# A change to a kernel

A Trainium2 kernel in raw Bass. Each change is traced through the code before it is run; then its result is given, and at the end why.

## The inputs

From the reference program:

~~~python
D_MODEL = 2048
BATCH = 1
SEQ = 256
DEPTH = 1
GRID_W = 64
CTX_LEN = 256
NA_HEADS = 8
NA_HEAD_DIM = 128
NA_WIDTH = NA_HEADS * NA_HEAD_DIM
NA_WIN_ROWS = 8
NA_WIN_COLS = 16
DIFF_HEADS = 8
DIFF_HEAD_DIM = 64
DIFF_V_DIM = 2 * DIFF_HEAD_DIM
DIFF_QK_WIDTH = DIFF_HEADS * 2 * DIFF_HEAD_DIM
DIFF_V_WIDTH = DIFF_HEADS * DIFF_V_DIM
N_QKV = 3 * NA_WIDTH + 2 * DIFF_QK_WIDTH + DIFF_V_WIDTH
N_GATE = 2 * D_MODEL
D_FF = 5632
CONV_WIDTH = 3
Q_BLOCK = 128
ROPE_BASE = 10000.0
EPS = 1e-6
kernel_name = "hybrid_natten_diffattn_convffn_dit_block"
_drawn_inputs = setup_inputs
def setup_inputs(seed: int = 0) -> dict:
    key = jax.random.key(seed)
    ks = jax.random.split(key, 24)
    f = jnp.float32
    nrm = lambda k, shp, s: jax.random.normal(k, shp, f) * s
    return {
        "x": nrm(ks[0], (BATCH, SEQ, D_MODEL), 1.0),
        "c": nrm(ks[1], (BATCH, D_MODEL), 1.0),
        "ctx": nrm(ks[2], (BATCH, CTX_LEN, D_MODEL), 1.0),
        "c_ctx": nrm(ks[3], (D_MODEL,), 1.0),
        "ada_w": nrm(ks[4], (DEPTH, D_MODEL, 6 * D_MODEL), 0.5 * D_MODEL ** -0.5),
        "ada_b": nrm(ks[5], (DEPTH, 6 * D_MODEL), 0.02),
        "norm1_g": 1.0 + nrm(ks[6], (DEPTH, D_MODEL), 0.05),
        "w_in": nrm(ks[7], (DEPTH, D_MODEL, N_QKV + N_GATE), D_MODEL ** -0.5),
        "na_rpb": nrm(ks[8], (DEPTH, NA_HEADS, 2 * NA_WIN_ROWS - 1, 2 * NA_WIN_COLS - 1), 0.1),
        "diff_lambda": nrm(ks[9], (DEPTH, 4, DIFF_HEAD_DIM), 0.1),
        "diff_norm_g": 1.0 + nrm(ks[10], (DEPTH, DIFF_V_DIM), 0.05),
        "w_branch_a": nrm(ks[11], (DEPTH, NA_WIDTH, D_MODEL), NA_WIDTH ** -0.5),
        "w_branch_b": nrm(ks[12], (DEPTH, DIFF_V_WIDTH, D_MODEL), DIFF_V_WIDTH ** -0.5),
        "w_out": nrm(ks[13], (DEPTH, D_MODEL, D_MODEL), D_MODEL ** -0.5),
        "norm2_g": 1.0 + nrm(ks[14], (DEPTH, D_MODEL), 0.05),
        "ffn_w_up": nrm(ks[15], (DEPTH, D_MODEL, 2 * D_FF), D_MODEL ** -0.5),
        "ffn_conv_w": nrm(ks[16], (DEPTH, CONV_WIDTH, 2 * D_FF), CONV_WIDTH ** -0.5),
        "ffn_conv_b": nrm(ks[17], (DEPTH, 2 * D_FF), 0.02),
        "ffn_w_down": nrm(ks[18], (DEPTH, D_FF, D_MODEL), D_FF ** -0.5),
        "final_norm_g": 1.0 + nrm(ks[19], (D_MODEL,), 0.05),
    }
def setup_inputs(seed=0):
    import zlib
    import numpy as np
    out = dict(_drawn_inputs(seed))
    spreads = {}
    factors = {'norm1_g': 8.0,
     'na_rpb': 8.0,
     'diff_lambda': 8.0,
     'diff_norm_g': 7.314,
     'norm2_g': 3.541,
     'ffn_conv_b': 8.0}
    for name, (base, spread) in spreads.items():
        noise = np.random.default_rng([zlib.crc32(name.encode()), seed]).standard_normal(out[name].shape)
        drawn = base * np.exp(spread * noise) if base else spread * noise
        out[name] = __import__('jax').numpy.asarray(drawn.astype(out[name].dtype))
    for name, factor in factors.items():
        out[name] = (out[name] * factor).astype(out[name].dtype)
    return out
~~~

## The kernel

This version passes the check below. Parts that the changes do not touch are left out, as marked.

~~~python
import math
from contextlib import ExitStack
import numpy as np
import concourse.bass as bass
from concourse import mybir
F32 = mybir.dt.float32
F32R = mybir.dt.float32r
ACT = mybir.ActivationFunctionType
ALU = mybir.AluOpType
AX = mybir.AxisListType
P = 128
D = 2048
SEQ = 256
GRID_W = 64
# ... lines 15 to 25 left out
MAP_DIM = 64
D_FF = 5632
TAPS = 3
EPS = 1e-6
# ... lines 30 to 33 left out
KC = D // P
TOK = SEQ // P
UNIT = 1024
GROUP = 512
TILES = GROUP // P
SLOTS = 8
SPLIT_SLOTS = 4
ADA_SLOTS = 4
FF_TILES = D_FF // P
FF_GROUPS = D_FF // GROUP
# ... lines 44 to 54 stand in the diff
QUARTERS = 4
SHARE = KC // QUARTERS
def head_units():
    units = [("ada", 0, kc) for kc in range(KC)]
    for q in range(1, QUARTERS):
        units += [("ada", q, kc) for kc in range(KC // 2)] + [("k", 2 * q - 2)]
        units += [("ada", q, kc) for kc in range(KC // 2, KC)] + [("k", 2 * q - 1)]
# ... lines 62 to 72 stand in the diff
C_IDENT, C_ROT, C_COS, C_SIN, C_MASK = 0, 128, 256, 512, 768
C_ALL = 832
V_C, V_CC, V_ADAB, V_N1, V_N2, V_CONV, V_CONVB, V_DNG = 0, 16, 32, 128, 144, 160, 424, 512
V_ALL = 513
def shape_constants():
# ... lines 78 to 93 left out
    col = np.arange(P) % GRID_W
# ... lines 95 to 98 left out
def block_program(nc, x, c, ctx, c_ctx, ada_w, ada_b, norm1_g, w_in, na_rpb, diff_lambda, diff_norm_g,
# ... lines 100 to 103 left out
    def place(name, at, shape, dtype=F32):
        return nc.alloc_sbuf_tensor_at(name, shape, dtype, offset=base + at)
    raw = place("raw", 0, [P, SLOTS, UNIT])
    w_hi = place("w_hi", 32 * kb, [P, SPLIT_SLOTS, UNIT], F32R)
    w_lo = place("w_lo", 48 * kb, [P, SPLIT_SLOTS, UNIT], F32R)
# ... lines 109 to 123 left out
    tokens = place("tokens", arena, [P, 2 * TOK, D])
# ... lines 125 to 132 left out
    g1_rows = place("g1_rows", arena + 32 * kb, [P, D])
    y = place("y", arena + 40 * kb, [P, TOK, GROUP])
    x2_normed = place("x2_normed", arena, [P, TOK, D])
    modulated2 = place("modulated2", arena + 16 * kb, [P, 4, 2, SEQ])
    hidden = place("hidden", arena, [P, FF_TILES, SEQ])
    att = 172 * kb
    aT = place("aT", att, [P, HEADS, SEQ])
# ... lines 140 to 146 stand in the diff
    scores = place("scores", tmp, [P, 3, 2 * SEQ])
    na_pT = place("na_pT", tmp + 6 * kb, [P, 2 * TOK, P])
    diff_e = place("diff_e", tmp, [P, 2, 2, 2 * SEQ])
    diff_sq = place("diff_sq", tmp, [P, HEADS * TOK, HD])
    bT = place("bT", tmp, [P, HEADS, SEQ])
    sig_a = place("sig_a", tmp, [P, TOK, GROUP])
    sig_b = place("sig_b", tmp + 4 * kb, [P, TOK, GROUP])
    f_hi = place("f_hi", tmp, [P, SPLIT_SLOTS, SEQ], F32R)
    f_lo = place("f_lo", tmp + 4 * kb, [P, SPLIT_SLOTS, SEQ], F32R)
    squares_out = place("squares_out", lat, [P, UNIT])
    final_tmp = place("final_tmp", con + 16 * kb, [P, TOK, D])
    at = 200 * kb
    def keep(name, shape, dtype=F32):
        nonlocal at
        t = place(name, at, shape, dtype)
        at += (4 * int(np.prod(shape[1:])) + 31) // 32 * 32
# ... lines 163 to 172 stand in the diff
    gain2 = keep("gain2", [P, KC])
    ones = keep("ones", [P, 1])
    rms1 = keep("rms1", [P, 2 * TOK])
    row_max = keep("row_max", [P, 3, 2])
    row_sum = keep("row_sum", [P, 3, 2])
    lam = keep("lam", [P, 2])
    warm = keep("warm", [P, 1])
    rms_o = keep("rms_o", [P, HEADS * TOK])
    dng = keep("dng", [P, 1])
    ssq2 = keep("ssq2", [P, TOK, 4])
# ... lines 183 to 190 left out
    ident = consts[:, C_IDENT:C_IDENT + P]
    rpb_pad = nc.dram_tensor("rpb_pad", [HEADS * RPB_ROWS, PAD_ROW], F32)
    ps = nc.alloc_psum_tensor("ps", [P, 8, GROUP], F32)
    with ExitStack() as es:
        def sem(name):
            return es.enter_context(nc.semaphore(name))
        def sems(name, n):
            return [sem(f"{name}{i}") for i in range(n)]
        raw_landed = sems("raw_landed", SLOTS)
        hi_ready = sems("hi_ready", SLOTS)
        lo_ready = sems("lo_ready", SLOTS)
        used = sems("used", SLOTS)
# ... lines 203 to 205 left out
        rows2_landed = sem("rows2_landed")
        tokens_landed = sem("tokens_landed")
        ctx_landed = sem("ctx_landed")
        vecs_turned = sem("vecs_turned")
        vecs_ready = sem("vecs_ready")
# ... lines 211 to 213 left out
        c_ready = sem("c_ready")
        lam_landed = sem("lam_landed")
        lam_step = sem("lam_step")
        lam_exp = sem("lam_exp")
        lam_ready = sem("lam_ready")
        squares1 = sem("squares1")
        rms1_step = sem("rms1_step")
# ... lines 221 to 233 stand in the diff
        mod_ready = sem("mod_ready")
        half_read = sem("half_read")
        kv_read = sem("kv_read")
        q_read = sem("q_read")
# ... lines 238 to 321 left out
        w_in_v = w_in[0].rearrange("(k p) n -> p k n", p=P)
# ... lines 323 to 341 left out
        def is_first(j):
            return isinstance(j, int) and j == 0
        @block.sync
        def _(sp):
            def load(j, s, src, parts=2):
                if not is_first(j):
                    sp.wait_ge(lo_ready[s], j)
                dst = raw[:, s, :].rearrange("p (a n) -> p a n", a=parts)
                sp.dma_start(dst, src).then_inc(raw_landed[s], 16)
# ... lines 351 to 371 stand in the diff
                cols = [g * GROUP + (col - GROUP) for col in (GATE_A, GATE_B, 0)]
                for n in range(2):
                    for s in range(SLOTS):
                        load(jobs[n], s, w_in_v[:, 2 * s:2 * s + 2, bass.ds(cols[n], GROUP)])
                col = cols[2]
                for s in range(SLOTS):
                    src = (pa_v, pb_v)[s // 4]
                    load(jobs[2], s, src[:, 2 * (s % 4):2 * (s % 4) + 2, bass.ds(col, GROUP)])
            with sp.Fori(1, D // GROUP + 1) as g:
                job, col = sp.snap(g + (JOB_OUT - 1)), g * GROUP - GROUP
# ... lines 382 to 389 left out
            with sp.Fori(1, FF_GROUPS) as g:
                job = sp.snap(g + (JOB_DOWN - 1))
                rows = [TILES * g + (t - TILES) for t in range(TILES)]
# ... lines 393 to 395 left out
            for s in range(SLOTS):
                row, half = FF_TILES - TILES + s % TILES, s // TILES
                load(JOB_DOWN + FF_GROUPS - 1, s, down_v[:, row:row + 1, UNIT * half:UNIT * (half + 1)], parts=1)
            for t, half, ready, count in ((0, 0, out_ready, 1), (0, 1, out_ready, 2), (1, 0, out1_ready, 1),
                                          (1, 1, out_ready, 3)):
                at = slice(half * UNIT, (half + 1) * UNIT)
                sp.wait_ge(ready, count)
                sp.dma_start(out[0, t * P:(t + 1) * P, at], final_tmp[:, t, at]).then_inc(out_stored, 16)
            sp.wait_ge(out_stored, 16 * 2 * TOK)
        @block.gpsimd
        def _(pool):
# ... lines 407 to 423 left out
            pool.wait_ge(mod1_ready, QUARTERS)
# ... lines 425 to 447 left out
            pool.dma_start(x2[:], x[0].rearrange("(t p) n -> p t n", p=P)).then_inc(x2_landed, 16)
            pool.wait_ge(used[7], JOB_OUT)
            pool.dma_start(final_rows[:], final_norm_g.rearrange("(a n) -> a n", a=1).to_broadcast([P, D]))\
                .then_inc(final_landed, 16)
# ... lines 452 to 458 stand in the diff
                    act.wait_ge(used[s + SPLIT_SLOTS], j)
                act.copy(w_hi[:, s % SPLIT_SLOTS, :], raw[:, s, :]).then_inc(hi_ready[s], 1)
            def warm_up(func):
                act.activation(warm[:], ones[:], func)
            def by_row(vector):
                return vector.rearrange("a (k p) -> (a k) p", p=P)
            act.dma_start(param_rows[0:96, 1, :], by_row(ada_b)).then_inc(rows2_landed, 16)
            act.dma_start(param_rows[96:96 + KC, 1, :], by_row(norm1_g)).then_inc(rows2_landed, 16)
            act.dma_start(param_rows[96 + KC:P, 1, :], by_row(norm2_g)).then_inc(rows2_landed, 16)
            for tap in range(TAPS):
                act.dma_start(param_rows[0:2 * FF_TILES, 2 + tap, :], by_row(ffn_conv_w[0, tap:tap + 1, :]))\
                    .then_inc(rows2_landed, 16)
            act.dma_start(param_rows[0:2 * FF_TILES, 5, :], by_row(ffn_conv_b)).then_inc(rows2_landed, 16)
            act.dma_start(param_rows[2 * FF_TILES:2 * FF_TILES + 1, 5, :], diff_norm_g).then_inc(rows2_landed, 16)
            act.wait_ge(ones_ready, 1)
# ... lines 474 to 482 stand in the diff
                act.activation(junk[:], tokens[:, t, :], ACT.Square, accum_out=rms1[:, t:t + 1]).then_inc(squares1, 1)
            def root1(st):
                act.wait_ge(rms1_step, 3 * st + 1)
                part = rms1[:, st * TOK:(st + 1) * TOK]
# ... lines 487 to 497 stand in the diff
                if kc >= 4:
                    act.wait_ge(hT_ready, kc - 3)
                for st in range(2):
                    act.activation(modulated[:, kc % 4, st, :], ps[:, turn_bank(kc), st * SEQ:(st + 1) * SEQ],
                                   ACT.Identity, bias=shift1[:, st, kc:kc + 1],
                                   scale=gain1[:, st, kc:kc + 1]).then_inc(modulated_ready, 1)
            def read_result(j):
                kind, col = PROJECTIONS[j - JOB_NA]
                g = (col // GROUP) % 2
                b = 4 * (j % 2)
                act.wait_ge(used[7], j + 1)
                if kind == "k":
                    act.copy(kT[:, TILES * g:TILES * (g + 1), :], ps[:, b:b + 4, :]).then_inc(kv_read, 1)
                elif kind == "v":
                    act.copy(v_sb[:, :, g * GROUP:(g + 1) * GROUP], ps[:, b:b + 4, :])\
# ... lines 513 to 557 stand in the diff
                        round_hi(j, s)
                    if s == 3:
                        read_result(j - 1)
            for s in range(SPLIT_SLOTS - 1):
                round_hi(JOB_DIFF, s)
# ... lines 563 to 579 left out
            for n in range(N):
# ... lines 581 to 587 left out
                act.copy(na_pT[:], ps[:, 6 + n % 2, :].rearrange("p (a b) -> p a b", a=4)).then_inc(na_pT_ready, 1)
            for j in range(JOB_DIFF, JOB_MERGE):
                for s in range(SLOTS):
# ... lines 591 to 594 left out
                    if s == 4 and j == JOB_MERGE - 1:
                        act.wait_ge(na_out, HEADS * TOK)
                        act.copy(aT_hi[:], aT[:]).then_inc(aT_hi_ready, 1)
# ... lines 598 to 611 left out
            for n in range(N):
# ... lines 613 to 619 left out
                if n >= 1:
                    act.wait_ge(df_summed, n)
                    act.copy(diff_o[:, n - 1, :], ps[:, 6 + (n - 1) % 2, 0:P]).then_inc(df_out, 1)
            act.wait_ge(df_summed, N)
            act.copy(diff_o[:, N - 1, :], ps[:, 6 + (N - 1) % 2, 0:P]).then_inc(df_out, 1)
# ... lines 625 to 627 left out
            act.activation(rms_o[:], rms_o[:], ACT.Sqrt).then_inc(o_step, 1)
# ... lines 629 to 636 left out
            act.copy(bT_hi[:], bT[:]).then_inc(bT_hi_ready, 1)
# ... lines 638 to 641 left out
            def merge_group(g, first):
# ... lines 643 to 647 left out
                for s in range(SLOTS):
                    if not first or s >= 2:
                        round_hi(j + 1, s)
                    if s == 3:
                        act.wait_ge(used[7], j + 1)
# ... lines 653 to 707 left out
            def conv_begin(n, b):
                act.wait_ge(used[7], n + JOB_UP + 1)
                if not is_first(n):
                    act.wait_ge(conv_done, n)
                act.copy(conv_in[:], ps[:, b:b + 4, 0:SEQ]).then_inc(up_half_read, 1)
            def conv_middle(n, tile, dst):
                act.wait_ge(up_read, n + 1)
                for t in range(TILES):
                    act.activation(dst[:, t, :], conv_in[:, t, :], ACT.Identity,
                                   bias=vecs[:, bass.ds(tile + (V_CONVB + t), 1)],
                                   scale=vecs[:, bass.ds(tile + (V_CONV + 88 + t), 1)]).then_inc(conv_mid, 1)
# ... lines 719 to 746 left out
            def f_high(i, t, first):
                if not first:
                    act.wait_ge(used[2 * t + 1], i + JOB_DOWN)
# ... lines 750 to 767 left out
            for half in range(2):
                for t in range(TOK):
                    if half or t:
                        act.wait_ge(squares3, TOK * half + t)
                    act.wait_ge(x3_ready, TOK * half + t + 1)
                    act.activation(squares_out[:], x2[:, t, half * UNIT:(half + 1) * UNIT], ACT.Square,
                                   accum_out=ssq3[:, t, half:half + 1]).then_inc(squares3, 1)
                    if half == 1:
                        act.wait_ge(rms3_step, 4 * t + 2)
                        act.activation(rms3[:, t:t + 1], rms3[:, t:t + 1], ACT.Sqrt).then_inc(rms3_step, 1)
            act.wait_ge(rms3_step, 8)
            act.wait_ge(x3_weighted, TOK)
            part = final_tmp[:, 1, 0:UNIT]
            act.mul(part, part, rms3[:, 1:2]).then_inc(out1_ready, 1)
        @block.vector
        def _(dve):
            def split_lo(j, s):
                dve.wait_ge(hi_ready[s], j + 1)
                dve.tensor_tensor(w_lo[:, s % SPLIT_SLOTS, :], raw[:, s, :], w_hi[:, s % SPLIT_SLOTS, :],
                                  ALU.subtract).then_inc(lo_ready[s], 1)
            steps = 0
            def step(ins):
                nonlocal steps
                steps += 1
# ... lines 792 to 798 stand in the diff
            dve.wait_ge(exp_c_ready, 1)
# ... lines 800 to 826 stand in the diff
            def split_modulated(kc):
                dve.wait_ge(modulated_ready, 2 * kc + 2)
                dve.tensor_copy(hT[:, :, 0, kc, :], modulated[:, kc % 4, :, :]).then_inc(hT_hi_ready, 1)
                dve.wait_ge(hT_hi_ready, kc + 1)
                dve.tensor_tensor(hT[:, :, 1, kc, :], modulated[:, kc % 4, :, :], hT[:, :, 0, kc, :],
                                  ALU.subtract).then_inc(hT_ready, 1)
            def ada_step(g, kc):
                slot, turns = kc // 2 % ADA_SLOTS, KC // 2 // ADA_SLOTS
                dve.wait_ge(ada_landed[slot], 16 * (turns * g + kc // 2 // ADA_SLOTS + 1))
                raw_columns = ada_raw[:, slot, kc % 2, :]
# ... lines 837 to 842 left out
                else:
                    dve.wait_ge(ada_summed, KC * g + kc)
                    dve.scalar_tensor_tensor(acc, raw_columns, silu_c[:, kc:kc + 1], acc,
                                             ALU.mult, ALU.add).then_inc(ada_summed, 1)
            def read_mod(j):
                groups = ada_groups(j - 1)
                if groups:
                    first, n = 4 * groups[0], 4 * len(groups)
                    dve.wait_ge(mod_summed, groups[-1] + 1)
                    dve.tensor_tensor(mod[:, first:first + n], ps[:, ada_bank(j), 0:n],
                                      vecs[:, V_ADAB + 2 * KC + first:V_ADAB + 2 * KC + first + n],
                                      ALU.add).then_inc(mod_ready, len(groups))
            def read_result(j):
                kind, col = PROJECTIONS[j - JOB_NA]
                if kind != "q":
                    return
                g = (col // GROUP) % 2
                b = 4 * (j % 2)
                q = qT[:, TILES * g:TILES * (g + 1), :]
                dve.wait_ge(half_read, g + 1 + (2 if j >= JOB_DIFF else 0))
                dve.tensor_tensor(q, q, ps[:, b:b + 4, SEQ:2 * SEQ], ALU.add).then_inc(q_read, 1)
            def ada_steps(j, s):
                steps = [(g, kc) for g in ada_groups(j) for kc in range(KC)]
# ... lines 866 to 871 stand in the diff
                                         lam_in[:, (2 * m + 1) * MAP_DIM:(2 * m + 2) * MAP_DIM], 1.0, 0.0,
                                         ALU.mult, ALU.add, lam[:, m:m + 1]).then_inc(lam_step, 1)
# ... lines 874 to 930 stand in the diff
                        read_mod(j)
                    if j > JOB_NA + 1 or s >= 2:
                        split_lo(j, s)
# ... lines 934 to 936 left out
            for s in range(SPLIT_SLOTS - 1):
                split_lo(JOB_DIFF, s)
# ... lines 939 to 968 left out
            for n in range(N):
                dve.wait_ge(na_exp, n + 1)
                dve.reciprocal(row_sum[:, n % 3, 0:1], row_sum[:, n % 3, 0:1]).then_inc(na_recip, 1)
# ... lines 972 to 981 left out
            def rope(n):
# ... lines 983 to 987 left out
                dve.tensor_tensor(rope_tmp[:, n % 2, :, :], ps[:, b, :].rearrange("p (a q) -> p a q", a=2), sin,
                                  ALU.mult).then_inc(rope_sin, 1)
                dve.tensor_tensor(x, x, cos, ALU.mult).then_inc(rope_cos, 1)
                dve.wait_ge(rope_sin, n + 1)
                dve.wait_ge(rope_cos, n + 1)
                dve.tensor_tensor(x, x, rope_tmp[:, n % 2, :, :], ALU.add).then_inc(roped, 1)
            for j in range(JOB_DIFF, JOB_MERGE):
                for s in range(SLOTS):
# ... lines 996 to 1004 left out
                    if j == JOB_MERGE - 1:
                        if s == 7:
                            dve.wait_ge(aT_hi_ready, 1)
                            dve.tensor_tensor(aT_lo[:], aT[:], aT_hi[:], ALU.subtract).then_inc(aT_ready, 1)
# ... lines 1009 to 1023 left out
            for n in range(N):
                dve.wait_ge(df_exp, 2 * n + 2)
                dve.reciprocal(row_sum[:, n % 3, :], row_sum[:, n % 3, :]).then_inc(df_recip, 1)
# ... lines 1027 to 1151 left out
            def conv_sides(n, tile, dst):
# ... lines 1153 to 1158 left out
                for t in range(TILES):
                    ins = dve.scalar_tensor_tensor(dst[:, t, 0:SEQ - 1], conv_in[:, t, 1:SEQ],
# ... lines 1161 to 1191 left out
            def down_job(i, first, last=False):
                for s in range(SLOTS):
                    split_lo(i + JOB_DOWN, s)
                    t = s if last else s // 2
                    if (last and s < TILES) or (not last and s % 2 == 0):
                        dve.wait_ge(f_hi_ready, TILES * i + t + 1)
                        dve.tensor_tensor(f_lo[:, t:t + 1, :], hidden[:, bass.ds(TILES * i + t, 1), :],
                                          f_hi[:, t:t + 1, :], ALU.subtract).then_inc(f_lo_ready, 1)
                    if first:
                        up_steps(FF_GROUPS - 1, s)
            def add_down(half):
                at = slice(half * UNIT, (half + 1) * UNIT)
                for t in range(TOK):
                    if half:
                        if t == 0:
                            dve.wait_ge(down_tile, 1)
                        else:
                            dve.wait_ge(used[7], JOB_DOWN + FF_GROUPS)
                    b = 4 * half + 2 * t
                    dve.tensor_tensor(final_tmp[:, t, at], ps[:, b:b + 2, :].rearrange("p a n -> p (a n)"),
                                      g2_rows[:, at], ALU.mult).then_inc(out3_gated, 1)
                    dve.wait_ge(out3_gated, 2 * half + t + 1)
                    dve.tensor_tensor(x2[:, t, at], x2[:, t, at], final_tmp[:, t, at], ALU.add)\
                        .then_inc(x3_ready, 1)
            def weigh(half, t):
                at = slice(half * UNIT, (half + 1) * UNIT)
                dve.wait_ge(x3_ready, TOK * half + t + 1)
# ... lines 1219 to 1225 left out
            dve.wait_ge(used[3], JOB_DOWN + FF_GROUPS)
# ... lines 1227 to 1231 left out
            for t in range(TOK):
                factor = rms3[:, t:t + 1]
                dve.wait_ge(squares3, TOK + t + 1)
                dve.tensor_reduce(factor, ssq3[:, t, :], AX.X, ALU.add).then_inc(rms3_step, 1)
                dve.wait_ge(rms3_step, 4 * t + 1)
                dve.tensor_scalar(factor, factor, 1.0 / D, EPS, ALU.mult, ALU.add).then_inc(rms3_step, 1)
                weigh(1, t)
                dve.wait_ge(rms3_step, 4 * t + 3)
                dve.reciprocal(factor, factor).then_inc(rms3_step, 1)
                dve.wait_ge(rms3_step, 4 * t + 4)
                dve.wait_ge(x3_weighted, TOK + t + 1)
                for half in ((0, 1), (1,))[t]:
                    part = final_tmp[:, t, half * UNIT:(half + 1) * UNIT]
                    dve.tensor_scalar(part, part, factor, None, ALU.mult).then_inc(out_ready, 1)
        @block.tensor
        def _(pe):
            def take(j, s):
                pe.wait_ge(lo_ready[s], j + 1)
            def row4(s):
                return s % SPLIT_SLOTS
            pe.wait_ge(ident_landed, 16)
# ... lines 1253 to 1267 stand in the diff
                    pe.wait_ge(normed1, 2 * TOK)
                if kc >= 2:
                    pe.wait_ge(modulated_ready, 2 * (kc - 1))
                if kc % SHARE == 1:
                    pe.wait_ge(mod1_ready, kc // SHARE + 1)
                for t in range(2 * TOK):
                    mm = pe.transpose(ps[:, turn_bank(kc), t * P:(t + 1) * P], tokens[:, t, kc * P:(kc + 1) * P],
                                      ident)
                mm.then_inc(tokens_turned, 1)
            def turn_mod(q):
                pe.wait_ge(mod_rows_ready, q + 1)
# ... lines 1279 to 1296 stand in the diff
                pe.matmul(o, w_hi[:, row4(slot), at], hT[:, :, 0, kc, :], start=(kc == 0), stop=False)
                pe.matmul(o, w_hi[:, row4(slot), at], hT[:, :, 1, kc, :], start=False, stop=False)
                return pe.matmul(o, w_lo[:, row4(slot), at], hT[:, :, 0, kc, :], start=False, stop=(kc == KC - 1))
            def unit_k(s, slot, t, b):
                for i in range(2):
                    mm = products_k(slot, t, b, 2 * s + i, i)
# ... lines 1303 to 1319 stand in the diff
                                turn_tokens(KC - 3)
# ... lines 1321 to 1337 stand in the diff
                            turn_mod(q)
                        if since == 4:
                            turn_tokens(kc + 1)
                        if since == 7:
                            turn_tokens(kc + 2)
                    elif q < QUARTERS - 1:
                        if since == 1:
                            turn_tokens(kc + 1)
                        if since == 5:
# ... lines 1347 to 1349 left out
            def sum_mod(g, j):
                b, col = ada_bank(j), TILES * ada_groups(j - 1).index(g)
# ... lines 1352 to 1388 left out
            def df_scores(n):
# ... lines 1390 to 1393 left out
                for m in range(2):
                    half = slice(m * MAP_DIM, (m + 1) * MAP_DIM)
                    pe.matmul(ps[:, 2 * (n % 2) + m, :], qT[half, h, t * P:(t + 1) * P], kT[half, h, :],
                              start=True, stop=True).then_inc(df_scored, 1)
            def projection(j):
                kind, _ = PROJECTIONS[j - JOB_NA]
# ... lines 1400 to 1407 left out
                for s in range(SLOTS):
# ... lines 1409 to 1423 left out
                    mm.then_inc(used[s], 1)
# ... lines 1425 to 1505 left out
            def part(t):
                return lambda kc, n: t[:, kc, n * P:(n + 1) * P]
            def spread(n, col, b):
                for kc in range(KC):
                    mm = pe.matmul(ps[:, b + kc // 4, (kc % 4) * P:(kc % 4 + 1) * P],
                                   mod[:, col + kc:col + kc + 1].to_broadcast([P, P]), ident,
                                   start=True, stop=True)
                mm.then_inc(n, 1)
# ... lines 1514 to 1595 left out
            def both(kc):
                return h2T[:, kc, :, :]
# ... lines 1598 to 1618 left out
            def down_job(i, first, last):
                for s in range(SLOTS):
                    take(i + JOB_DOWN, s)
                    half, t = divmod(s, TILES) if last else (s % 2, s // 2)
# ... lines 1623 to 1660 left out
~~~

## The check

Each version is built for the chip and then run in the instruction-level simulator with its race detector on. The run must end, and the outputs must be finite and agree with the reference within bounds. A version can fail by a data race, a semaphore race, a deadlock, NaN or inf, wrong values, a read of memory that it has not written, or a refusal by the build. The simulator fills memory that was never written with NaN and refuses most reads of bytes that still belong to an earlier tile.

## Change 1, to the kernel above

~~~diff
--- before.py
+++ after.py
@@ -44,11 +44,11 @@
 QA, KA, VA, QB, KB, VB = (n * WIDTH for n in range(6))
 GATE_A = 6 * WIDTH
 GATE_B = GATE_A + D
-JOB_NA = 8
-JOB_DIFF = 14
-JOB_MERGE = 20
-JOB_OUT = 32
-JOB_UP = 36
+JOB_NA = 0
+JOB_DIFF = 6
+JOB_MERGE = 12
+JOB_OUT = 24
+JOB_UP = 28
 JOB_DOWN = JOB_UP + 2 * FF_GROUPS
 PROJECTIONS = [("k", KA), ("k", KA + GROUP), ("v", VA), ("v", VA + GROUP), ("q", QA), ("q", QA + GROUP),
                ("k", KB), ("k", KB + GROUP), ("v", VB), ("v", VB + GROUP), ("q", QB), ("q", QB + GROUP)]
@@ -62,11 +62,18 @@
     return units + [("k", 2 * QUARTERS - 2), ("k", 2 * QUARTERS - 1)]
 HEAD = head_units()
 ENDS = [HEAD.index(("ada", q, KC - 1)) for q in range(QUARTERS)]
-ADA_BANKS = (0, 4, 4, 4)
+ADA_BANKS = (0, 4, 5, 4)
+PIECES = 4
+PIECE = UNIT // PIECES
+PIECE_AT = [32 * n for n in range(PIECES)]
 MOD_BANK = 6
+def ada_before(u):
+    return sum(kind == "ada" for kind, *_ in HEAD[:u])
+def loads_before(j, s):
+    return HEAD.index(("k", s)) // SLOTS if isinstance(j, int) and j == 0 else len(HEAD) // SLOTS - 1 + j
 def turn_bank(kc):
     return 7 - kc % 2
-ADA_JOBS = [9, 9, 10, 10, 11, 11, 12, 13, 14, 14, 15, 15, 16, 16, 17, 17]
+ADA_JOBS = [1, 1, 2, 2, 3, 3, 4, 5, 6, 6, 7, 7, 8, 8, 9, 9]
 ADA_GROUPS = len(ADA_JOBS)
 ADA_BEFORE_NA = sum(j < JOB_DIFF for j in ADA_JOBS)
 ADA_FIRST_COL = 2 * D
@@ -140,7 +147,7 @@
     diff_o = place("diff_o", att, [P, HEADS * TOK, HD])
     ada_acc = place("ada_acc", att + 8 * kb, [P, 2, GROUP])
     ada_raw = place("ada_raw", att + 12 * kb, [P, ADA_SLOTS, 2, GROUP])
-    mod_rows = place("mod_rows", att, [4, 2, UNIT])
+    mod_rows = place("mod_rows", att, [PIECE_AT[-1] + 2, 2, PIECE])
     x2 = place("x2", att, [P, TOK, D])
     tmp = 192 * kb
     param_rows = place("param_rows", tmp, [P, 6, P])
@@ -163,10 +170,9 @@
         return t
     consts = keep("consts", [P, C_ALL])
     vecs = keep("vecs", [P, V_ALL])
-    c_parts = keep("c_parts", [P, 4 * KC + P], F32R)
+    c_pair = keep("c_pair", [P, 2 * KC + 32])
     silu_c = keep("silu_c", [P, 2 * KC])
     exp_c = keep("exp_c", [P, 2 * KC])
-    mod_sums = keep("mod_sums", [P, 2 * SHARE, 2])
     gain1 = keep("gain1", [P, 2, KC])
     shift1 = keep("shift1", [P, 2, KC])
     mod = keep("mod", [P, 4 * ADA_GROUPS])
@@ -221,13 +227,13 @@
         normed1 = sem("normed1")
         mod_rows_ready = sem("mod_rows_ready")
         mod_cols_ready = sem("mod_cols_ready")
-        mod_cols_summed = sem("mod_cols_summed")
         mod1_step = sem("mod1_step")
         mod1_ready = sem("mod1_ready")
         tokens_turned = sem("tokens_turned")
         modulated_ready = sem("modulated_ready")
         hT_hi_ready = sem("hT_hi_ready")
         hT_ready = sem("hT_ready")
+        ada1_used = sem("ada1_used")
         ada_landed = sems("ada_landed", ADA_SLOTS)
         ada_summed = sem("ada_summed")
         mod_summed = sem("mod_summed")
@@ -351,21 +357,32 @@
             sp.dma_start(ident, constants[:, C_IDENT:C_IDENT + P]).then_inc(ident_landed, 16)
             sp.dma_start(param_rows[0:16, 0, :], c.rearrange("a (k p) -> (a k) p", p=P)).then_inc(rows_landed, 16)
             sp.dma_start(param_rows[16:32, 0, :], c_ctx.rearrange("(k p) -> k p", p=P)).then_inc(rows_landed, 16)
-            sp.dma_start(tokens[:, 0:TOK, :], x[0].rearrange("(t p) n -> p t n", p=P)).then_inc(tokens_landed, 16)
-            sp.dma_start(tokens[:, TOK:2 * TOK, :],
-                         ctx[0].rearrange("(t p) n -> p t n", p=P)).then_inc(ctx_landed, 16)
             shift_scale = ada_w[0][:, 0:2 * D].rearrange("(k p) (b n) -> p k b n", p=P, b=2)
             for u, (kind, *unit) in enumerate(HEAD):
+                slot, last = u % SLOTS, u - SLOTS
+                if last >= 0 and HEAD[last][0] == "ada":
+                    sp.wait_ge(ada1_used, ada_before(last) + 1)
                 if kind == "ada":
                     q, kc = unit
-                    load(u // SLOTS, u % SLOTS, shift_scale[:, kc, :, GROUP * q:GROUP * (q + 1)])
+                    if last >= 0 and HEAD[last][0] == "k":
+                        sp.wait_ge(lo_ready[slot], 1)
+                    sp.dma_start(raw[:, slot, :].rearrange("p (a n) -> p a n", a=2),
+                                 shift_scale[:, kc, :, GROUP * q:GROUP * (q + 1)]).then_inc(raw_landed[slot], 16)
                 else:
                     s, = unit
-                    load(u // SLOTS, u % SLOTS, w_in_v[:, 2 * s:2 * s + 2, KA:KA + GROUP])
-                if u == SLOTS:
+                    load(0, s, w_in_v[:, 2 * s:2 * s + 2, KA:KA + GROUP])
+                if u == 5:
+                    sp.dma_start(tokens[:, 0:TOK, :],
+                                 x[0].rearrange("(t p) n -> p t n", p=P)).then_inc(tokens_landed, 16)
+                if u == 8:
+                    sp.dma_start(tokens[:, TOK:2 * TOK, :],
+                                 ctx[0].rearrange("(t p) n -> p t n", p=P)).then_inc(ctx_landed, 16)
+                if u == KC:
                     sp.dma_start(consts[:, P:C_ALL], constants[:, P:C_ALL]).then_inc(consts_landed, 16)
             for n, (_, col) in list(enumerate(PROJECTIONS))[1:]:
                 for s in range(SLOTS):
+                    if n == 1 and s == 0:
+                        sp.wait_ge(ada1_used, ada_before(len(HEAD)))
                     load(JOB_NA + n, s, w_in_v[:, 2 * s:2 * s + 2, col:col + GROUP])
             with sp.Fori(1, D // GROUP + 1) as g:
                 jobs = [sp.snap(3 * g + (JOB_MERGE - 3 + n)) for n in range(3)]
@@ -452,7 +469,7 @@
         @block.scalar
         def _(act):
             def round_hi(j, s):
-                act.wait_ge(raw_landed[s], 16 * j + 16)
+                act.wait_ge(raw_landed[s], 16 * loads_before(j, s) + 16)
                 if s >= SPLIT_SLOTS:
                     act.wait_ge(used[s - SPLIT_SLOTS], j + 1)
                 elif not is_first(j):
@@ -474,9 +491,6 @@
             warm_up(ACT.Exp)
             act.wait_ge(vecs_ready, 1)
             act.activation(exp_c[:], vecs[:, V_C:V_C + 2 * KC], ACT.Exp, scale=-1.0).then_inc(exp_c_ready, 1)
-            act.wait_ge(lam_step, 2)
-            act.activation(lam[:], lam[:], ACT.Exp).then_inc(lam_exp, 1)
-            warm_up(ACT.Sqrt)
             def square_tokens(t):
                 if t:
                     act.wait_ge(squares1, t)
@@ -487,11 +501,10 @@
                 act.activation(part, part, ACT.Sqrt).then_inc(rms1_step, 1)
             def read_mod_rows(q):
                 u, b = ENDS[q], ADA_BANKS[q]
-                act.wait_ge(used[u % SLOTS], u // SLOTS + 1)
+                act.wait_ge(ada1_used, ada_before(u) + 1)
                 if q >= 2:
                     act.wait_ge(mod_cols_ready, q - 1)
-                act.copy(mod_rows[:, q % 2, :].rearrange("p (a n) -> p a n", a=2), ps[0:4, b:b + 2, :])\
-                    .then_inc(mod_rows_ready, 1)
+                act.copy(mod_rows[:, q % 2, :], ps[0:PIECE_AT[-1] + 2, b, 0:PIECE]).then_inc(mod_rows_ready, 1)
             def modulate(kc):
                 act.wait_ge(mod1_ready, kc // SHARE + 1)
                 act.wait_ge(tokens_turned, kc + 1)
@@ -513,45 +526,30 @@
                         .then_inc(kv_read, 1)
                 else:
                     act.copy(qT[:, TILES * g:TILES * (g + 1), :], ps[:, b:b + 4, 0:SEQ]).then_inc(half_read, 1)
-            act.wait_ge(tokens_landed, 16)
-            square_tokens(0)
-            square_tokens(1)
-            root1(0)
-            act.wait_ge(ctx_landed, 16)
-            square_tokens(2)
-            square_tokens(3)
-            root1(1)
-            for u in range(len(HEAD) + 2):
-                round_hi(u // SLOTS, u % SLOTS)
-                if u - 3 in ENDS:
-                    read_mod_rows(ENDS.index(u - 3))
-                for q in range(QUARTERS):
-                    kc, since = SHARE * q, u - ENDS[q]
-                    if q == 0:
-                        if since == 6:
-                            modulate(kc)
-                        if since == 7:
-                            modulate(kc + 1)
-                        if since == 9:
-                            modulate(kc + 2)
-                        if since == 12:
-                            modulate(kc + 3)
-                    elif q < QUARTERS - 1:
-                        if since == 4:
-                            modulate(kc)
-                        if since == 5:
-                            modulate(kc + 1)
-                        if since == 8:
-                            modulate(kc + 2)
-                        if since == 11:
-                            modulate(kc + 3)
-                    else:
-                        if since == 4:
-                            modulate(kc)
-                            modulate(kc + 1)
-                        if since == 5:
-                            modulate(kc + 2)
-                            modulate(kc + 3)
+            act.wait_ge(lam_step, 2)
+            act.activation(lam[:], lam[:], ACT.Exp).then_inc(lam_exp, 1)
+            warm_up(ACT.Sqrt)
+            for st in range(2):
+                act.wait_ge((tokens_landed, ctx_landed)[st], 16)
+                square_tokens(2 * st)
+                square_tokens(2 * st + 1)
+                root1(st)
+            for q in range(QUARTERS):
+                if q:
+                    round_hi(0, 2 * q - 1)
+                read_mod_rows(q)
+                if q == QUARTERS - 1:
+                    round_hi(0, 2 * q)
+                for kc in range(SHARE * q, SHARE * q + 2):
+                    modulate(kc)
+                if q == QUARTERS - 1:
+                    round_hi(0, 2 * q + 1)
+                for kc in range(SHARE * q + 2, SHARE * q + 4):
+                    modulate(kc)
+                if q < QUARTERS - 1:
+                    round_hi(0, 2 * q)
+            for s in range(2):
+                round_hi(1, s)
             for j in range(JOB_NA + 1, JOB_DIFF):
                 for s in range(SLOTS):
                     if j > JOB_NA + 1 or s >= 2:
@@ -792,7 +790,7 @@
                 ins.then_inc(start_dve, 1)
                 dve.wait_ge(start_dve, steps)
             dve.memset(ones[:], 1.0).then_inc(ones_ready, 1)
-            step(dve.memset(c_parts[:].bitcast(F32), 0.0))
+            step(dve.memset(c_pair[:], 0.0))
             dve.wait_ge(vecs_turned, 1)
             dve.tensor_copy(vecs[:, 0:2 * KC], ps[:, 2, 0:2 * KC]).then_inc(vecs_ready, 1)
             dve.wait_ge(vecs_ready, 1)
@@ -800,27 +798,18 @@
             step(dve.tensor_scalar(exp_c[:], exp_c[:], 1.0, None, ALU.add))
             step(dve.reciprocal(exp_c[:], exp_c[:]))
             step(dve.tensor_tensor(silu_c[:], vecs[:, V_C:V_C + 2 * KC], exp_c[:], ALU.mult))
-            for st in range(2):
-                part = c_parts[:, 0:4 * KC].rearrange("p (k f) -> p f k", f=4)
-                step(dve.tensor_copy(part[:, 2 * st, :], silu_c[:, st * KC:(st + 1) * KC]))
-                dve.tensor_tensor(part[:, 2 * st + 1, :], silu_c[:, st * KC:(st + 1) * KC], part[:, 2 * st, :],
-                                  ALU.subtract).then_inc(c_ready, 1)
+            dve.tensor_copy(c_pair[:, 0:2 * KC].rearrange("p (k s) -> p s k", s=2),
+                            silu_c[:].rearrange("p (s k) -> p s k", s=2)).then_inc(c_ready, 1)
             def modulation1(q):
                 at = slice(SHARE * q, SHARE * (q + 1))
+                sums = ps[:, MOD_BANK, 0:4 * SHARE].rearrange("p (m k s) -> p m s k", m=2, s=2)
                 def spread(v):
                     return vecs[:, v + SHARE * q:v + SHARE * (q + 1)].unsqueeze(1).to_broadcast([P, 2, SHARE])
-                def both(m):
-                    return mod_sums[:, m * SHARE:(m + 1) * SHARE, :].rearrange("p k s -> p s k")
                 dve.wait_ge(mod_cols_ready, q + 1)
                 if q == 0:
                     dve.wait_ge(vecs_ready, 4)
-                else:
-                    dve.wait_ge(mod1_step, 2 * q)
-                dve.tensor_reduce(mod_sums[:], ps[:, MOD_BANK, 0:8 * SHARE].rearrange("p (n s f) -> p n s f", s=2, f=2),
-                                  AX.X, ALU.add).then_inc(mod_cols_summed, 1)
-                dve.wait_ge(mod_cols_summed, q + 1)
-                dve.tensor_tensor(gain1[:, :, at], both(1), spread(V_ADAB + KC), ALU.add).then_inc(mod1_step, 1)
-                dve.tensor_tensor(shift1[:, :, at], both(0), spread(V_ADAB), ALU.add).then_inc(mod1_step, 1)
+                dve.tensor_tensor(gain1[:, :, at], sums[:, 1], spread(V_ADAB + KC), ALU.add).then_inc(mod1_step, 1)
+                dve.tensor_tensor(shift1[:, :, at], sums[:, 0], spread(V_ADAB), ALU.add).then_inc(mod1_step, 1)
                 dve.wait_ge(mod1_step, 2 * q + 2)
                 dve.scalar_tensor_tensor(gain1[:, :, at], gain1[:, :, at], 1.0, spread(V_N1), ALU.add, ALU.mult)\
                     .then_inc(mod1_ready, 1)
@@ -866,6 +855,18 @@
                 n = len(steps) // SLOTS
                 for g, kc in steps[s * n:(s + 1) * n]:
                     ada_step(g, kc)
+            def mean_square1(st):
+                part = rms1[:, st * TOK:(st + 1) * TOK]
+                dve.wait_ge(squares1, TOK * (st + 1))
+                dve.tensor_scalar(part, part, 1.0 / D, EPS, ALU.mult, ALU.add).then_inc(rms1_step, 1)
+            def inverse_root1(st):
+                part = rms1[:, st * TOK:(st + 1) * TOK]
+                dve.wait_ge(rms1_step, 3 * st + 2)
+                dve.reciprocal(part, part).then_inc(rms1_step, 1)
+                dve.wait_ge(rms1_step, 3 * st + 3)
+            def norm_tokens(t):
+                dve.tensor_scalar(tokens[:, t, :], tokens[:, t, :], rms1[:, t:t + 1], None, ALU.mult)\
+                    .then_inc(normed1, 1)
             dve.wait_ge(lam_landed, 16)
             for m in range(2):
                 dve.tensor_tensor_reduce(lam_prod[:, m, :], lam_in[:, 2 * m * MAP_DIM:(2 * m + 1) * MAP_DIM],
@@ -874,57 +875,36 @@
             dve.wait_ge(lam_exp, 1)
             step(dve.tensor_tensor(lam[:, 0:1], lam[:, 1:2], lam[:, 0:1], ALU.subtract))
             dve.tensor_scalar(lam[:, 0:1], lam[:, 0:1], -LAMBDA_INIT, None, ALU.add).then_inc(lam_ready, 1)
+            mean_square1(0)
+            inverse_root1(0)
+            norm_tokens(0)
+            norm_tokens(1)
             dve.wait_ge(vecs_turned, 2)
             dve.tensor_copy(vecs[:, 2 * KC:512], ps[:, 3, 2 * KC:512]).then_inc(vecs_ready, 1)
             dve.tensor_copy(vecs[:, 512:513], ps[:, 2, 88:89]).then_inc(vecs_ready, 1)
             dve.wait_ge(vecs_ready, 3)
             dve.tensor_scalar(dng[:], vecs[:, V_DNG:V_DNG + 1], 1.0 - LAMBDA_INIT, None, ALU.mult)\
                 .then_inc(vecs_ready, 1)
-            def norm_tokens(st):
-                part = rms1[:, st * TOK:(st + 1) * TOK]
-                dve.wait_ge(squares1, TOK * (st + 1))
-                dve.tensor_scalar(part, part, 1.0 / D, EPS, ALU.mult, ALU.add).then_inc(rms1_step, 1)
-                dve.wait_ge(rms1_step, 3 * st + 2)
-                dve.reciprocal(part, part).then_inc(rms1_step, 1)
-                dve.wait_ge(rms1_step, 3 * st + 3)
-                for t in range(st * TOK, (st + 1) * TOK):
-                    dve.tensor_scalar(tokens[:, t, :], tokens[:, t, :], rms1[:, t:t + 1], None, ALU.mult)\
-                        .then_inc(normed1, 1)
-            norm_tokens(0)
-            norm_tokens(1)
-            for u in range(len(HEAD) + 2):
-                split_lo(u // SLOTS, u % SLOTS)
-                for q in range(QUARTERS):
-                    kc, since = SHARE * q, u - ENDS[q]
-                    if q == 0:
-                        if since == 3:
-                            modulation1(q)
-                        if since == 6:
-                            split_modulated(kc)
-                        if since == 7:
-                            split_modulated(kc + 1)
-                        if since == 9:
-                            split_modulated(kc + 2)
-                        if since == 12:
-                            split_modulated(kc + 3)
-                    elif q < QUARTERS - 1:
-                        if since == 4:
-                            modulation1(q)
-                            split_modulated(kc)
-                        if since == 5:
-                            split_modulated(kc + 1)
-                        if since == 8:
-                            split_modulated(kc + 2)
-                        if since == 11:
-                            split_modulated(kc + 3)
-                    else:
-                        if since == 4:
-                            modulation1(q)
-                            split_modulated(kc)
-                            split_modulated(kc + 1)
-                        if since == 5:
-                            split_modulated(kc + 2)
-                            split_modulated(kc + 3)
+            mean_square1(1)
+            inverse_root1(1)
+            norm_tokens(2)
+            norm_tokens(3)
+            for q in range(QUARTERS):
+                if q:
+                    split_lo(0, 2 * q - 1)
+                if q == QUARTERS - 1:
+                    split_lo(0, 2 * q)
+                modulation1(q)
+                for kc in range(SHARE * q, SHARE * q + 2):
+                    split_modulated(kc)
+                if q == QUARTERS - 1:
+                    split_lo(0, 2 * q + 1)
+                for kc in range(SHARE * q + 2, SHARE * q + 4):
+                    split_modulated(kc)
+                if q < QUARTERS - 1:
+                    split_lo(0, 2 * q)
+            for s in range(2):
+                split_lo(1, s)
             for j in range(JOB_NA + 1, JOB_DIFF):
                 for s in range(SLOTS):
                     if s == 3:
@@ -1253,15 +1233,7 @@
             pe.wait_ge(rows_landed, 32)
             pe.transpose(ps[:, 2, 0:2 * KC], param_rows[0:2 * KC, 0, :], consts[0:2 * KC, 0:2 * KC])\
                 .then_inc(vecs_turned, 1)
-            pe.wait_ge(rows2_landed, 128)
-            pe.wait_ge(vecs_ready, 1)
-            pe.transpose(ps[:, 3, V_ADAB:V_ADAB + P], param_rows[:, 1, :], ident)
-            for tap in range(TAPS):
-                pe.transpose(ps[:, 3, V_CONV + 88 * tap:V_CONV + 88 * (tap + 1)], param_rows[0:88, 2 + tap, :],
-                             consts[0:88, 0:88])
-            pe.transpose(ps[:, 3, V_CONVB:V_CONVB + 88], param_rows[0:88, 5, :], consts[0:88, 0:88])
-            pe.transpose(ps[:, 2, 0:89], param_rows[0:89, 5, :], consts[0:89, 0:89]).then_inc(vecs_turned, 1)
-            pe.wait_ge(c_ready, 2)
+            pe.wait_ge(c_ready, 1)
             pe.wait_ge(ones_ready, 1)
             def turn_tokens(kc):
                 if kc == 0:
@@ -1279,18 +1251,19 @@
                 if q:
                     pe.wait_ge(modulated_ready, 2 * SHARE * q)
                 for n in range(2 * SHARE):
-                    mm = pe.transpose(ps[:, MOD_BANK, 4 * n:4 * n + 4], mod_rows[:, q % 2, n * P:(n + 1) * P],
-                                      consts[0:4, 0:4])
+                    at, col = PIECE_AT[n * P // PIECE], n * P % PIECE
+                    mm = pe.transpose(ps[:, MOD_BANK, 2 * n:2 * n + 2], mod_rows[at:at + 2, q % 2, col:col + P],
+                                      consts[at:at + 2, at:at + 2])
                 mm.then_inc(mod_cols_ready, 1)
             def unit_ada(u, q, kc):
-                if kc == 0 and q:
-                    pe.wait_ge(mod_rows_ready, q)
-                for half in range(2):
-                    for w in (w_hi, w_lo):
-                        mm = pe.matmul(ps[:, ADA_BANKS[q] + half, :], c_parts[:, 4 * kc:4 * kc + P],
-                                       w[:, row4(u % SLOTS), half * GROUP:(half + 1) * GROUP],
-                                       start=(kc == 0 and w is w_hi), stop=(kc == KC - 1 and w is w_lo))
-                return mm
+                slot = u % SLOTS
+                if kc == 0 and q == QUARTERS - 1:
+                    pe.wait_ge(mod_rows_ready, q - 1)
+                pe.wait_ge(raw_landed[slot], 16 * (u // SLOTS) + 16)
+                for n, at in enumerate(PIECE_AT):
+                    mm = pe.matmul(ps[at:at + 32, ADA_BANKS[q], 0:PIECE], c_pair[:, 2 * kc:2 * kc + 32],
+                                   raw[:, slot, n * PIECE:(n + 1) * PIECE], start=(kc == 0), stop=(kc == KC - 1))
+                mm.then_inc(ada1_used, 1)
             def products_k(slot, t, b, kc, i):
                 o = ps[:, b + t, :].rearrange("p (a n) -> p a n", a=2)
                 at = slice(i * GROUP + t * P, i * GROUP + (t + 1) * P)
@@ -1303,17 +1276,16 @@
                 return mm
             for u, (kind, *unit) in enumerate(HEAD):
                 if kind == "ada":
-                    take(u // SLOTS, u % SLOTS)
-                    mm = unit_ada(u, *unit)
+                    unit_ada(u, *unit)
                 else:
                     s, = unit
                     if s == 0:
                         pe.wait_ge(vecs_ready, 3)
                     if s < SLOTS - 2:
                         pe.wait_ge(hT_ready, 2 * s + 2)
-                        take(u // SLOTS, u % SLOTS)
+                        take(0, s)
                         for t in range(TILES):
-                            mm = unit_k(s, u % SLOTS, t, 0)
+                            mm = unit_k(s, s, t, 0)
                             if s % 2 and t == 0:
                                 turn_mod((s + 1) // 2)
                             if s == SLOTS - 3 and t == 2:
@@ -1321,17 +1293,26 @@
                             if s == 0 and t == 1:
                                 turn_tokens(3)
                     else:
-                        take(u // SLOTS, u % SLOTS)
+                        take(0, s)
                         for i in range(2):
                             pe.wait_ge(hT_ready, 2 * s + i + 1)
                             for t in range(TILES):
-                                mm = products_k(u % SLOTS, t, 0, 2 * s + i, i)
+                                mm = products_k(s, t, 0, 2 * s + i, i)
                                 if s == SLOTS - 2 and t == 1:
                                     turn_tokens(KC - 2 + i)
-                mm.then_inc(used[u % SLOTS], 1)
+                    mm.then_inc(used[s], 1)
+                if u == 8:
+                    pe.wait_ge(rows2_landed, 128)
+                    pe.wait_ge(vecs_ready, 1)
+                    pe.transpose(ps[:, 3, V_ADAB:V_ADAB + P], param_rows[:, 1, :], ident)
+                    for tap in range(TAPS):
+                        pe.transpose(ps[:, 3, V_CONV + 88 * tap:V_CONV + 88 * (tap + 1)], param_rows[0:88, 2 + tap, :],
+                                     consts[0:88, 0:88])
+                    pe.transpose(ps[:, 3, V_CONVB:V_CONVB + 88], param_rows[0:88, 5, :], consts[0:88, 0:88])
+                    pe.transpose(ps[:, 2, 0:89], param_rows[0:89, 5, :], consts[0:89, 0:89]).then_inc(vecs_turned, 1)
                 for q in range(QUARTERS):
                     kc, since = SHARE * q, u - ENDS[q]
-                    if since == -3:
+                    if since == (0 if q == 0 else -3):
                         turn_tokens(kc)
                     if q == 0:
                         if since == 2:
~~~

### Trace

1. The diff, hunk by hunk.
- Constants: every JOB_ number falls by 8. ADA_BANKS becomes (0, 4, 5, 4). PIECE is 256 and PIECE_AT is [0, 32, 64, 96]. `ada_before` and `loads_before` are new.
- Buffers: `mod_rows` becomes [98, 2, 256], `c_pair` [P, 64] replaces `c_parts`, and `mod_sums` goes.
- Semaphores: `ada1_used` is new and `mod_cols_summed` goes.
- Sync: the head loads wait on `ada1_used` or `lo_ready`, and the token loads move to u = 5 and u = 8.
- Scalar: new target in `round_hi`, a moved lambda exp, a one-bank `read_mod_rows`, and a new head order by quarter.
- Vector: `c_pair` is filled, `modulation1` reads PSUM directly, the norm helpers are split, and the head order is new.
- Tensor: `unit_ada` multiplies raw fp32 in four column pieces, `turn_mod` reads four row bases, the parameter transposes move after u = 8, and `turn_tokens(0)` moves to since 0.

2. Numbering of HEAD. q = 0 is u 0..15, and q = 1 has ada at 16..23, k0 at 24, ada at 25..32, k1 at 33. Then come ada 34..41, k2 at 42, ada 43..50, k3 at 51, ada 52..59, k4 at 60, ada 61..68, k5 at 69, k6 at 70, k7 at 71. So len is 72, ENDS = [15, 32, 50, 68], and k unit s always has u % 8 = s (24 gives 0, 42 gives 2, 71 gives 7).

3. Do the `raw_landed` targets agree with the loads? `loads_before(0, 0)` is 24 // 8 = 3, so `round_hi(0, 0)` waits for 64, the fourth load of slot 0. For job 1 it gives 72 // 8 - 1 + 1 = 9, so 160, the tenth load. For s = 7 in job 0 it is 8, so 144. The counts agree, and the `used`, `hi_ready` and `lo_ready` counts start at job 0, which matches the JOB_ shift.

4. Can a load overwrite a raw slot still in use? At u = 8, last = 0 and the wait is `ada1_used` >= 1, the completion of unit 0's last matmul. At u = 24 it is unit 16, 17 units done. At u = 32, last = 24 is k0, and the wait is `sp.wait_ge(lo_ready[slot], 1)`, which follows both readers of the raw data. At job 1, slot 0 waits for all 64 ada units, and `load` waits `lo_ready[s]` >= 1. Each load is issued after the preceding one in its slot was consumed, so no two DMAs share a count.

5. Operands of `unit_ada`. The stationary slice at kc = 15 is columns 30..61, inside the 64 zeroed by the memset. Both are fp32. Outputs are partitions at..at+31, 1 KiB of one bank. `start` clears one bank by quadrant, and the four pieces lie in four quadrants, so none clears another. The copy of 98 partitions reads rows all written, since each matmul writes 32.

6. Is `c_pair` ordered? The memset runs through `step`, then the copy increments `c_ready` to 1, and the tensor engine waits `c_ready` >= 1. Closed. The exp for lambda waits `lam_step` >= 2; the vector engine issues the two lambda products after filling `c_pair` and before any wait on `squares1`, so that exchange progresses.

7. `turn_mod` takes rows at 0, 32, 64 and 96 and writes `ps[:, MOD_BANK, ...]` on all quadrants. Could transposes from different row tiles write one bank at once? The Trainium skill's PSUM page says different row tiles may not access one bank at the same time and that software must order them. The diff shows no wait between n = 1 and n = 2. The same skill's TensorE page says such matmuls overlap when row groups differ. This remains a possible bank conflict; whether the check flags it for transposes of this size is not shown.

8. Head order on the tensor engine, first quarter. After u = 15: `since == (0 if q == 0 else -3)`, so `turn_tokens(0)`. After u = 17: `turn_mod(0)`. After u = 19: `turn_tokens(1)`. After u = 22: `turn_tokens(2)`. The next token turn is inside k0 at u = 24: `if s == 0 and t == 1: turn_tokens(3)`. That stands after `pe.wait_ge(hT_ready, 2 * s + 2)`, which needs 2, and after `take(0, s)`, which needs `lo_ready[0]` >= 1. Each `turn_tokens` gives one increment, so `tokens_turned` is 3 when k0 begins.

9. Does the scalar engine supply `hi_ready[0]` in that state? For q = 0 it runs `read_mod_rows(0)`, `modulate(0)`, `modulate(1)`, `modulate(2)`, `modulate(3)`, and only then `if q < QUARTERS - 1: round_hi(0, 2 * q)`, that is `round_hi(0, 0)`. `modulate(3)` holds `act.wait_ge(tokens_turned, kc + 1)`, so 4. The queue stands at 3 turns. The fourth comes after `take(0, 0)`, which needs `split_lo(0, 0)`, which needs `hi_ready[0]` >= 1, which needs `round_hi(0, 0)` behind that wait. This is a closed cycle.

10. Does another engine or hidden line break it? The vector engine has the same order: `split_modulated(3)` waits `modulated_ready` >= 8 before `split_lo(0, 0)`. For q = 1 the unit tests cannot act before k0, since since = -3 falls at u = 29; the left-out lines 1347 to 1349 are in that later branch. In the old code, `round_hi` for u = 24 ran before `modulate(3)` at since 12 (u = 27), so the turn inside k0 could be reached. The new order removes this.

11. The other quarters, for comparison. For q = 1, turns 4, 5 and 6 come at u = 29, 33 and 37, before k2 at 42; the turn for 7 is among the left-out lines. For q = 3, `round_hi(0, 6)` precedes `modulate(12)` and `round_hi(0, 7)` precedes `modulate(14)`, so k6 can start and issue its turns. Only the first quarter is printed with a cycle.

12. Weighing. The possible bank conflict of step 7 lies at u = 17, earlier in time, but it depends on overlap and on whether it is detected. The cycle of steps 8 and 9 holds on every schedule: scalar waits for `tokens_turned` 4, tensor for `lo_ready[0]` 1, vector for `modulated_ready` 8, and the sync queue stops at u = 32. The forecast is a deadlock in k0.

Verdict before the run: it deadlocks (chance of passing: 4 in 100).

### Result

The version failed with a data race.

~~~text
PsumBankConflict: PSUM bank conflict (core 0): PE WRITE(ps) and the earlier PE WRITE(ps) both use PSUM bank 6, partitions 0-31, and nothing orders them: the earlier instruction is PE instruction #85 and engine PE is only synchronized with PE instructions through #71. PSUM collision: two Tensor Engine matmuls from different row tiles (stationary operands at SBUF partitions 0 and 32, tiling mode 32x128) write the same PSUM bank quadrant (partitions 0-127 and 0-127) without ordering. The PE array runs different row tiles of one tiling mode concurrently; on trn2 this is NRT error 1004 (PSUM_COLLISION) at 4 or more fp32 columns per matmul and silently wrong sums at 1-2 columns.
Prior Instruction I-4972 :  PE Matmult out=[dt.float32@ps_set+3074:[[4096, 128], [1, 2]]] in=[dt.float32@consts_97_set:[[832, 2], [1, 2]], dt.float32@mod_rows_83_set+128:[[512, 2], [1, 128]]] start_tensor_calc=True stop_tensor_calc=True is_transpose=True tile_size=(32, 128) tile_position=(0, 0) 
Current Instruction I-4973 :  PE Matmult out=[dt.float32@ps_set+3076:[[4096, 128], [1, 2]]] in=[dt.float32@consts_97_set+26656:[[832, 2], [1, 2]], dt.float32@mod_rows_83_set+16384:[[512, 2], [1, 128]]] start_tensor_calc=True stop_tensor_calc=True is_transpose=True tile_size=(32, 128) tile_position=(32, 0) 
~~~

## Trying a fix

Step 7: offsets 3074 and 3076 are n = 1 and n = 2 in bank 6, from `mod_rows` partitions 0 and 32. Using one full-height row tile removes the overlap. The hidden cycle of steps 8 and 9 needs `round_hi(0, 0)` and `split_lo(0, 0)` before the fourth chunk.

~~~diff
--- before.py
+++ after.py
@@ -545,8 +545,8 @@
                 if q == QUARTERS - 1:
                     round_hi(0, 2 * q + 1)
-                for kc in range(SHARE * q + 2, SHARE * q + 4):
-                    modulate(kc)
+                modulate(SHARE * q + 2)
                 if q < QUARTERS - 1:
                     round_hi(0, 2 * q)
+                modulate(SHARE * q + 3)
             for s in range(2):
                 round_hi(1, s)
@@ -900,8 +900,8 @@
                 if q == QUARTERS - 1:
                     split_lo(0, 2 * q + 1)
-                for kc in range(SHARE * q + 2, SHARE * q + 4):
-                    split_modulated(kc)
+                split_modulated(SHARE * q + 2)
                 if q < QUARTERS - 1:
                     split_lo(0, 2 * q)
+                split_modulated(SHARE * q + 3)
             for s in range(2):
                 split_lo(1, s)
@@ -1251,8 +1251,10 @@
                 if q:
                     pe.wait_ge(modulated_ready, 2 * SHARE * q)
-                for n in range(2 * SHARE):
-                    at, col = PIECE_AT[n * P // PIECE], n * P % PIECE
-                    mm = pe.transpose(ps[:, MOD_BANK, 2 * n:2 * n + 2], mod_rows[at:at + 2, q % 2, col:col + P],
-                                      consts[at:at + 2, at:at + 2])
+                rows = PIECE_AT[-1] + 2
+                picks = consts[0:rows, C_IDENT:C_IDENT + P].rearrange("p (i r) -> p i r", i=PIECES)[:, :, 0:2]
+                outs = ps[:, MOD_BANK, 0:4 * SHARE].rearrange("p (i h s) -> p h i s", i=PIECES, s=2)
+                for h in range(PIECE // P):
+                    mm = pe.matmul(outs[:, h], mod_rows[:, q % 2, h * P:(h + 1) * P], picks,
+                                   start=True, stop=True)
                 mm.then_inc(mod_cols_ready, 1)
             def unit_ada(u, q, kc):
~~~

Each matmul contracts 98 rows, so both use one row tile; identity columns 0, 1, 32, 33, 64, 65, 96 and 97 pick the same values into the same 16 columns. The unused rows are finite and meet zeros. Three token turns precede k0, so the moved `round_hi` and `split_lo` can run and free the fourth. The strided operands and the left-out turns remain risks, but their counts look consistent. Chance of passing: 80 in 100.

The patched version passed the check.

The run confirms that the three hunks together pass; none was tested alone, and the patched version was not run on a chip. The bank fault is cured: both matmuls contract 98 rows from partition 0, so they use one row tile, and together they fill the 16 columns that the eight transposes filled. Given up are the two-row transposes and any overlap between their row tiles. The reordering covers three quarters, though only the first shows a cycle in printed lines.

## Why change 1 failed

The deciding rule is in the Trainium skill's PSUM page and in the message: different row tiles may not write one bank quadrant at the same time, and software must order them. Queue order alone does not. The same change of row tile stands at n = 3 to 4 and n = 5 to 6.

Before the change, all four rows started at partition 0 with `consts[0:4, 0:4]`, one row tile. The fault is real on trn2: at two columns the message gives silently wrong sums. These transposes were not run on a chip.

The trace in hindsight. Step 7 named the right pair, then stopped at "This remains a possible bank conflict". The printed bases, the common bank and the missing wait settle it, and the skill page warns even of 1-2 columns. Step 12 then ranked the conflict below the deadlock because "it depends on overlap". A missing order needs no overlap in one particular run, and `turn_mod(0)` after u = 17 is met before k0 at u = 24.

The cycle of steps 8 and 9 follows from the printed code but was never seen in a run, since the conflict came first. The patched version lacks it: for the first three quarters `round_hi` and `split_lo` now come before the fourth chunk's `modulate` and `split_modulated`.

Step 11 states turn 6 at u = 37 as fact, but the body under `if since == 5:` is left out.

To carry over. When transposes or matmuls are changed to read operands at partition bases in different row tiles of one tiling mode, check whether their outputs share a PSUM bank and quadrant with no wait between them for the earlier one's completion. Count such a pair, with no explicit drain between them either, as certain, and rank it by where it stands in the queue.
